# A change to a kernel

A Trainium2 kernel in Tile. Each change is traced through the code before it is run; then its result is given, and at the end why.

## The inputs

From the reference program:

~~~python
D_MODEL = 1024
BATCH = 1
SEQ = 1024
DEPTH = 2
CHUNK = 64
Q_BLOCK = 128
N_MIXERS = 2
ATTN_HEADS = 8
ATTN_HEAD_DIM = D_MODEL // (2 * ATTN_HEADS)
ATTN_V_DIM = 2 * ATTN_HEAD_DIM
ROPE_THETA = 10000.0
LAMBDA_STD = 0.1
D_RNN = D_MODEL
RG_BLOCK = 256
RG_HEADS = D_RNN // RG_BLOCK
CONV_WIDTH = 4
RG_C = 8.0
D_FF = 4 * D_MODEL
NORM_EPS = 1e-6
SUBLN_EPS = 1e-5
kernel_name = "hybrid_diffattn_rglru_streaming"
_first_inputs = setup_inputs
_narrow_inputs = setup_inputs
~~~

The reference program's inputs, by name, type and shape:

~~~text
x: float32 [1, 1024, 1024]
mix_norm_g: float32 [2, 1024]
mlp_norm_g: float32 [2, 1024]
attn_w_qkv: float32 [1, 1024, 3072]
attn_w_o: float32 [1, 1024, 1024]
attn_lq1: float32 [1, 64]
attn_lk1: float32 [1, 64]
attn_lq2: float32 [1, 64]
attn_lk2: float32 [1, 64]
attn_subln_g: float32 [1, 128]
rec_w_x: float32 [1, 1024, 1024]
rec_w_y: float32 [1, 1024, 1024]
rec_conv_w: float32 [1, 4, 1024]
rec_conv_b: float32 [1, 1024]
rec_w_a: float32 [1, 4, 256, 256]
rec_b_a: float32 [1, 1024]
rec_w_i: float32 [1, 4, 256, 256]
rec_b_i: float32 [1, 1024]
rec_lambda: float32 [1, 1024]
rec_w_o: float32 [1, 1024, 1024]
mlp_w1: float32 [2, 1024, 4096]
mlp_w2: float32 [2, 4096, 1024]
final_norm_g: float32 [1024]
~~~

## The kernel

This version passes the check below.

~~~python
import math
from contextlib import ExitStack
import numpy as np
import concourse.bass as bass
import concourse.tile as tile
from concourse import mybir
from concourse.masks import make_identity
F32 = mybir.dt.float32
F32R = mybir.dt.float32r
AF = mybir.ActivationFunctionType
ALU = mybir.AluOpType
AX = mybir.AxisListType
P = 128
D = 1024
S = 1024
NK = D // P
NT = S // P
H = 8
HD = 64
DFF = 4096
CH = 512
EPS = 1e-6
SUBLN_EPS = 1e-5
LAMBDA_INIT = 0.8 - 0.6 * math.exp(-0.3 * 0)
NEG = -3.0e38
def rope_tables():
    inv = np.float32(1.0) / np.power(10000.0, np.arange(0, HD, 2) / HD).astype(np.float32)
    ang = np.arange(S, dtype=np.float32)[:, None] * inv[None, :]
    cos = np.cos(ang.astype(np.float64)).astype(np.float32).T
    sin = np.sin(ang.astype(np.float64)).astype(np.float32).T
    c = np.concatenate([cos, cos, cos, cos], axis=0)
    s = np.concatenate([-sin, sin, -sin, sin], axis=0)
    return np.ascontiguousarray(c), np.ascontiguousarray(s)
class Trunk:
    def __init__(self, ctx, tc, ins, out):
        self.tc, self.nc, self.ins, self.out = tc, tc.nc, ins, out
        self.const = ctx.enter_context(tc.tile_pool(name="const", bufs=1))
        self.big = ctx.enter_context(tc.tile_pool(name="big", bufs=1))
        self.small = ctx.enter_context(tc.tile_pool(name="small", bufs=4))
        self.dram = ctx.enter_context(tc.tile_pool(name="dram", bufs=1, space=bass.MemoryType.DRAM))
        self.ps = ctx.enter_context(tc.tile_pool(name="ps", bufs=1, space=bass.MemoryType.PSUM))
        self.ps1 = ctx.enter_context(tc.tile_pool(name="ps1", bufs=2, space=bass.MemoryType.PSUM))
        self.n = 0
        self.turn = 0
        self.w_lo = None
    def t4(self, name, dt=F32, shape=(P, 1024), tag="T"):
        self.n += 1
        return self.big.tile(list(shape), dt, tag=tag, name=f"{name}_{self.n}", bufs=BUFS[tag])
    def raw(self, src, shape):
        t = self.t4("raw", F32, shape, "R")
        self.nc.sync.dma_start(out=t, in_=src)
        return t
    def sm(self, name, w, bufs=4):
        return self.small.tile([P, w], F32, tag=name, name=name, bufs=bufs)
    def acc2(self):
        self.n += 1
        return self.ps.tile([P, 1024], F32, tag="S", name=f"acc_{self.n}", bufs=2)
    def accg(self):
        self.n += 1
        return self.ps.tile([P, 512], F32, tag="G", name=f"acg_{self.n}", bufs=2)
    def acc1(self):
        self.n += 1
        return self.ps1.tile([P, 512], F32, tag="B", name=f"acb_{self.n}")
    def split(self, src, shape, name, tag="T", hi_eng=None, lo_eng=None):
        nc = self.nc
        hi = self.t4(name + "h", F32R, shape, tag)
        lo = self.t4(name + "l", F32R, shape, tag)
        if hi_eng is None:
            nc.scalar.activation(out=hi, in_=src, func=AF.Copy)
        else:
            hi_eng.tensor_copy(out=hi, in_=src)
        (lo_eng or nc.vector).tensor_tensor(out=lo, in0=src, in1=hi.bitcast(F32), op=ALU.subtract)
        return hi, lo
    def mm3(self, out, lh, ll, rh, rl, start, stop):
        mm = self.nc.tensor.matmul
        mm(out, lh, rh, start=start, stop=False)
        mm(out, lh, rl, start=False, stop=False)
        mm(out, ll, rh, start=False, stop=stop)
    def w_cols(self, w, c0):
        raw = self.raw(w[:, c0 : c0 + P].rearrange("(k p) m -> p k m", p=P), (P, NK, P))
        return self.split(raw, (P, NK, P), "w", "W", lo_eng=self.w_lo)
    def setup(self):
        nc, ins, c = self.nc, self.ins, self.const
        self.ident = c.tile([P, P], F32, name="ident")
        make_identity(nc, self.ident)
        self.ones = c.tile([P, 1], F32, name="ones")
        nc.vector.memset(self.ones, 1.0)
        self.mhalf = c.tile([P, NT], F32, name="mhalf")
        nc.vector.memset(self.mhalf, -0.5)
        warm = c.tile([P, 1], F32, name="warm")
        nc.scalar.activation(out=warm, in_=self.ones, func=AF.Square)
    def load_columns(self, names, part):
        nc, ins, c = self.nc, self.ins, self.const
        rows = self.t4("rows", F32, (P, P))
        at = 0
        for name in names:
            src = ins[name]
            src = src.rearrange("o a (k p) -> (o a k) p", p=P) if len(src.shape) == 3 else src.rearrange("a (k p) -> (a k) p", p=P)
            n = src.shape[0]
            nc.sync.dma_start(out=rows[at : at + n], in_=src)
            self.col[name] = (part, at)
            at += n
        ps = self.acc1()
        nc.tensor.transpose(ps[:, :at], rows[:at], self.ident[:at, :at])
        cols = c.tile([P, at], F32, name=f"cols{part}")
        nc.vector.tensor_copy(out=cols, in_=ps[:, :at])
        self.cols.append(cols)
    def vec(self, name, k, n=1):
        part, at = self.col[name]
        return self.cols[part][:, at + k : at + k + n]
    def lambda_full(self):
        nc, ins = self.nc, self.ins
        l4 = self.t4("l4", F32, (P, 4, HD))
        for i, n in enumerate(("attn_lq1", "attn_lk1", "attn_lq2", "attn_lk2")):
            nc.sync.dma_start(out=l4[:, i, :], in_=ins[n].to_broadcast([P, HD]))
        pr = self.t4("lpr", F32, (P, 2, HD))
        nc.vector.tensor_tensor(out=pr, in0=l4[:, 0::2, :], in1=l4[:, 1::2, :], op=ALU.mult)
        sm = self.sm("lsum", 2, 1)
        nc.vector.tensor_reduce(out=sm, in_=pr, axis=AX.X, op=ALU.add)
        base = self.sm("lbase", 2, 1)
        nc.vector.memset(base, math.e)
        ex = self.sm("lexp", 2, 1)
        nc.gpsimd.tensor_tensor(out=ex, in0=base, in1=sm, op=ALU.pow)
        self.neglam = self.const.tile([P, 1], F32, name="neglam")
        nc.vector.scalar_tensor_tensor(out=self.neglam, in0=ex[:, 1:2], scalar=LAMBDA_INIT, in1=ex[:, 0:1],
                                       op0=ALU.subtract, op1=ALU.subtract)
    def rsqrt_small(self, src, scale, eps, w):
        nc = self.nc
        ms = self.sm("ms", w)
        nc.vector.tensor_scalar(out=ms, in0=src, scalar1=scale, scalar2=eps, op0=ALU.mult, op1=ALU.add)
        r = self.sm("rstd", w)
        nc.gpsimd.tensor_tensor(out=r, in0=ms, in1=self.mhalf[:, :w], op=ALU.pow)
        return r
    def load_rows(self, t, tag):
        xt = self.t4("xt", tag=tag)
        self.nc.sync.dma_start(out=xt, in_=self.ins["x"][0][t * P : (t + 1) * P, :])
        return xt
    def turn_rows(self, t, xt):
        nc = self.nc
        ts = slice(t * P, (t + 1) * P)
        mid = self.t4("xm", F32, (P, 4, P))
        kept = self.t4("xk", F32, (P, NK, P))
        for half, ps in ((0, self.acc2()), (4, self.accg())):
            for k in range(4):
                nc.tensor.transpose(ps[:, k * P : (k + 1) * P], xt[:, (half + k) * P : (half + k + 1) * P], self.ident)
            for k in range(4):
                src, g = ps[:, k * P : (k + 1) * P], self.vec("mix_norm_g", half + k)
                hi, lo = self.xg[half + k][0][:, ts], self.xg[half + k][1][:, ts]
                if half == 0:
                    nc.vector.tensor_scalar(out=hi, in0=src, scalar1=g, scalar2=None, op0=ALU.mult)
                    nc.vector.scalar_tensor_tensor(out=lo, in0=src, scalar=g, in1=hi.bitcast(F32), op0=ALU.mult, op1=ALU.subtract)
                else:
                    m = mid[:, k, :]
                    nc.scalar.activation(out=m, in_=src, func=AF.Copy, scale=g)
                    nc.scalar.activation(out=hi, in_=m, func=AF.Copy)
                    nc.gpsimd.tensor_tensor(out=lo, in0=m, in1=hi.bitcast(F32), op=ALU.subtract)
            nc.vector.tensor_copy(out=kept[:, half : half + 4, :], in_=ps.rearrange("p (k c) -> p k c", c=P)[:, 0:4, :])
        nc.sync.dma_start(out=self.xT.rearrange("(k p) c -> p k c", p=P)[:, :, ts], in_=kept)
    def row_stats(self, t, xt):
        nc = self.nc
        sq = self.t4("xsq")
        nc.scalar.activation(out=sq, in_=xt, func=AF.Square, accum_out=self.ss[:, t : t + 1])
        ms = self.sm("ms", 1)
        nc.vector.tensor_scalar(out=ms, in0=self.ss[:, t : t + 1], scalar1=1.0 / D, scalar2=EPS, op0=ALU.mult, op1=ALU.add)
        nc.gpsimd.tensor_tensor(out=self.rs[:, t : t + 1], in0=ms, in1=self.mhalf[:, :1], op=ALU.pow)
    def scaled_split(self, src, col, hi, lo):
        nc = self.nc
        nc.scalar.activation(out=hi, in_=src, func=AF.Copy, scale=col)
        nc.vector.scalar_tensor_tensor(out=lo, in0=src, scalar=col, in1=hi.bitcast(F32), op0=ALU.mult, op1=ALU.subtract)
    def norm_begin(self):
        self.new_xg = [None] * NK
        self.ssacc = None
    def norm_block(self, k, x, gname, g0):
        nc = self.nc
        hi, lo = self.t4("xgh", F32R), self.t4("xgl", F32R)
        self.scaled_split(x, self.vec(gname, g0 + k), hi, lo)
        self.new_xg[k] = (hi, lo)
        if self.ssacc is None:
            self.ssacc = self.t4("ssacc")
            nc.scalar.activation(out=self.ssacc, in_=x, func=AF.Square)
        else:
            sq = self.t4("sq")
            nc.scalar.activation(out=sq, in_=x, func=AF.Square)
            nc.vector.tensor_tensor(out=self.ssacc, in0=self.ssacc, in1=sq, op=ALU.add)
    def spread(self, r):
        nc = self.nc
        rb = self.t4("rstdb")
        for half in range(2):
            pb = self.acc1()
            for j in range(4):
                t = half * 4 + j
                nc.tensor.matmul(pb[:, j * P : (j + 1) * P], r[:, t : t + 1].to_broadcast([P, P]), self.ident,
                                 start=True, stop=True)
            nc.scalar.activation(out=rb[:, half * CH : (half + 1) * CH], in_=pb, func=AF.Copy)
        return rb
    def norm_later(self):
        nc = self.nc
        ssacc = self.ssacc
        got = []
        def get():
            if not got:
                ps = self.acc1()
                for j in range(NT):
                    nc.tensor.matmul(ps[:, j : j + 1], ssacc[:, j * P : (j + 1) * P], self.ones, start=True, stop=True)
                got.append(self.spread(self.rsqrt_small(ps[:, :NT], 1.0 / D, EPS, NT)))
            return got[0]
        return get
    def gemm_steps(self, w, xs, sel, evict, tag=None):
        wh, wl = w
        n = len(xs)
        mm = self.nc.tensor.matmul
        if tag is None:
            self.turn += 1
            tag = "SSG"[self.turn % 3]
        if tag == "S":
            groups = [(self.acc2(), slice(0, S))]
        else:
            groups = [(self.accg(), slice(half * CH, (half + 1) * CH)) for half in range(2)]
        for ps, span in groups:
            parts = [(slice(c - span.start, c - span.start + CH), slice(c, c + CH)) for c in range(span.start, span.stop, CH)]
            for k, (xh, xl) in enumerate(xs):
                a, b = wh[:, k, sel], wl[:, k, sel]
                for pc, cs in parts:
                    mm(ps[:, pc], a, xh[:, cs], start=(k == 0), stop=False)
                    mm(ps[:, pc], a, xl[:, cs], start=False, stop=False)
                for pc, cs in parts:
                    mm(ps[:, pc], b, xh[:, cs], start=False, stop=(k == n - 1))
                if k == n - 1:
                    evict(span, ps)
                yield len(parts)
    def gemm_block(self, w, xs, sel, evict):
        for _ in self.gemm_steps(w, xs, sel, evict):
            pass
    def proj_block(self, w, c0, evict):
        self.gemm_block(self.w_cols(w, c0), self.xg, slice(0, P), evict)
    def load_and_project_v(self):
        nc, w = self.nc, self.ins["attn_w_qkv"][0]
        self.xg = [(self.t4("xgh", F32R), self.t4("xgl", F32R)) for _ in range(NK)]
        self.oT = [[self.dram.tile([P, S], F32, name=f"o{p}T{h}") for p in "hl"] for h in range(H - 1)]
        self.xT = self.dram.tile([D, S], F32, name="xT")
        self.ss = self.const.tile([P, NT], F32, name="ss0")
        self.rs = self.const.tile([P, NT], F32, name="rs0")
        self.v = []
        for c in range(2):
            parts = []
            if c == 0:
                rows = [self.load_rows(0, "T")]
            raws = []
            for k2 in range(NK // 2):
                if c == 0 and k2 == 3:
                    rows.append(self.load_rows(1, "T"))
                raws.append(self.raw(w[k2 * 256 : (k2 + 1) * 256, 2 * D + c * CH : 2 * D + (c + 1) * CH]
                                     .rearrange("(k p) m -> p k m", p=P), (P, 2, CH)))
            if c == 0:
                parts.append(self.split(raws[0], (P, 2, CH), "wv", lo_eng=nc.gpsimd))
                self.turn_rows(0, rows[0])
            for k2 in range(len(parts), NK // 2):
                parts.append(self.split(raws[k2], (P, 2, CH), "wv", lo_eng=nc.gpsimd if c else nc.vector))
            if c == 0:
                self.turn_rows(1, rows[1])
            vt = [self.t4("v", F32, (P, 2, CH)) for _ in range(NT // 2)]
            for t in range(NT):
                ts = slice(t * P, (t + 1) * P)
                ps = self.acc1()
                if c == 0 and t + 2 < NT:
                    rows.append(self.load_rows(t + 2, "R"))
                for k in range(NK):
                    wh, wl = parts[k // 2]
                    xh, xl = self.xg[k]
                    self.mm3(ps, xh[:, ts], xl[:, ts], wh[:, k % 2, :], wl[:, k % 2, :], k == 0, k == NK - 1)
                if c == 0:
                    if t + 2 < NT:
                        self.turn_rows(t + 2, rows[t + 2])
                    self.row_stats(t, rows[t])
                nc.scalar.activation(out=vt[t // 2][:, t % 2, :], in_=ps, func=AF.Copy, scale=self.rs[:, t : t + 1])
            self.v.append(vt)
    def load_rope(self):
        nc = self.nc
        cos, sin = rope_tables()
        self.cos, self.sin = self.t4("cos"), self.t4("sin")
        nc.sync.dma_start(out=self.cos, in_=nc.inline_tensor(cos, name="rope_cos").ap())
        nc.sync.dma_start(out=self.sin, in_=nc.inline_tensor(sin, name="rope_sin").ap())
        rb = self.spread(self.rs)
        nc.vector.tensor_tensor(out=self.cos, in0=self.cos, in1=rb, op=ALU.mult)
        nc.gpsimd.tensor_tensor(out=self.sin, in0=self.sin, in1=rb, op=ALU.mult)
    def swap_halves(self, q):
        sw = self.t4("sw")
        for d in range(4):
            s = d ^ 1
            self.nc.sync.dma_start(out=sw[d * 32 : d * 32 + 32], in_=q[s * 32 : s * 32 + 32])
        return sw
    def rope(self, q, sw, then):
        nc = self.nc
        self.idle.tensor_tensor(out=q, in0=q, in1=self.cos, op=ALU.mult)
        nc.gpsimd.tensor_tensor(out=sw, in0=sw, in1=self.sin, op=ALU.mult)
        def add():
            nc.vector.tensor_tensor(out=q, in0=q, in1=sw, op=ALU.add)
            then()
        self.later(R1, add)
    def stack_q(self, q):
        nc = self.nc
        qs = [self.t4("qs", F32R), self.t4("qs", F32R)]
        for c, (a, b) in enumerate(ROWS):
            nc.vector.tensor_copy(out=qs[c][a], in_=q[a])
        for c, (a, b) in enumerate(ROWS):
            self.idle.tensor_tensor(out=qs[c][b], in0=q[a], in1=qs[c][a].bitcast(F32), op=ALU.subtract)
        return qs
    def stack_k(self, k):
        nc = self.nc
        k1 = self.t4("k1", F32R)
        nc.vector.tensor_copy(out=k1, in_=k)
        k2 = [self.t4("k2", F32R), self.t4("k2", F32R)]
        for c, (a, b) in enumerate(ROWS):
            nc.vector.tensor_copy(out=k2[c][b], in_=k1[a].bitcast(F32))
        for c, (a, b) in enumerate(ROWS):
            self.idle.tensor_tensor(out=k2[c][a], in0=k[a], in1=k1[a].bitcast(F32), op=ALU.subtract)
        return k1, k2
    def proj_steps(self, h, kind, w, tag):
        t = self.t4(kind)
        scale = HD ** -0.5 if kind == "q" else 1.0
        def evict(cs, ps):
            self.nc.scalar.activation(out=t[:, cs], in_=ps, func=AF.Copy, scale=scale)
        yield from self.gemm_steps(w, self.xg, slice(0, P), evict, tag)
        sw = self.swap_halves(t)
        def stack():
            if kind == "q":
                self.qk[h][0] = self.stack_q(t)
            else:
                self.qk[h][1:] = self.stack_k(t)
        self.later(R0, lambda: self.rope(t, sw, stack))
    def scores(self, h, i):
        nc = self.nc
        n = (i + 1) * P
        qs, k1, k2 = self.qk[h]
        sums = self.sm("sums", 2)
        nmax = self.sm("nmax", 2)
        p = [self.t4("p"), self.t4("p")]
        cols = slice(i * P, (i + 1) * P)
        def products(c, out):
            rows = slice(c * HD, (c + 1) * HD)
            for c0 in range(0, n, CH):
                c1 = min(n, c0 + CH)
                nc.tensor.matmul(out[:, c0:c1], qs[c][:, cols], k2[c][:, c0:c1], start=True, stop=False)
                nc.tensor.matmul(out[:, c0:c1], qs[c][rows, cols], k1[rows, c0:c1], start=False, stop=True)
        def exps(c, src):
            nc.scalar.activation(out=p[c][:, :n], in_=src, func=AF.Exp, bias=nmax[:, c : c + 1],
                                 accum_out=sums[:, c : c + 1])
        if n <= CH:
            ps = self.acc2().rearrange("p (c n) -> p c n", c=2)
            for c in range(2):
                products(c, ps[:, c, :])
            nc.vector.memset(ps[0:64, :, n - 64 : n], NEG)
            nc.vector.tensor_reduce(out=nmax, in_=ps[:, :, :n], axis=AX.X, op=ALU.max, negate=True)
            second = lambda: exps(1, ps[:, 1, :n])
            exps(0, ps[:, 0, :n])
        else:
            pss = []
            for c in range(2):
                ps = self.acc2()
                products(c, ps)
                nc.vector.memset(ps[0:64, n - 64 : n], NEG)
                nc.vector.tensor_reduce(out=nmax[:, c : c + 1], in_=ps[:, :n], axis=AX.X, op=ALU.max, negate=True)
                pss.append(ps)
            second = lambda: exps(1, pss[1][:, :n])
            exps(0, pss[0][:, :n])
        return p, sums, second
    def combine(self, i, p, sums):
        nc = self.nc
        n = (i + 1) * P
        r = self.sm("rsum", 2, 8)
        nc.vector.reciprocal(out=r, in_=sums)
        f = self.sm("fac", 1)
        nc.vector.scalar_tensor_tensor(out=f, in0=sums[:, 0:1], scalar=r[:, 1:2], in1=self.neglam, op0=ALU.mult, op1=ALU.mult)
        nc.vector.scalar_tensor_tensor(out=p[0][:, :n], in0=p[1][:, :n], scalar=f, in1=p[0][:, :n], op0=ALU.mult, op1=ALU.add)
        return p[0], r
    def keys_first(self, i, a):
        nc = self.nc
        aT = self.t4("aT")
        outs = []
        for j0 in range(0, i + 1, 4):
            j1 = min(i + 1, j0 + 4)
            ps = self.acc1()
            for j in range(j0, j1):
                nc.tensor.transpose(ps[:, (j - j0) * P : (j - j0 + 1) * P], a[:, j * P : (j + 1) * P], self.ident)
            outs.append((aT[:, j0 * P : j1 * P], ps[:, : (j1 - j0) * P]))
        return aT, outs
    def weighted(self, h, i, aT, r, o4, ss):
        nc = self.nc
        ps = self.acc1()
        v = self.v[h // 4]
        e = slice((h % 4) * P, (h % 4 + 1) * P)
        for j in range(i + 1):
            nc.tensor.matmul(ps[:, :P], aT[:, j * P : (j + 1) * P], v[j // 2][:, j % 2, e], start=(j == 0), stop=(j == i))
        nc.scalar.activation(out=o4[:, i % 4, :], in_=ps[:, :P], func=AF.Copy, scale=r[:, 0:1])
        sq = self.sm("osq", P, 2)
        nc.scalar.activation(out=sq, in_=o4[:, i % 4, :], func=AF.Square, accum_out=ss[:, i % 4 : i % 4 + 1])
    def subln(self, o4, ss):
        r = self.rsqrt_small(ss, 1.0 / P, SUBLN_EPS, 4)
        self.nc.gpsimd.tensor_tensor(out=o4, in0=o4, in1=r[:, :, None].to_broadcast([P, 4, P]), op=ALU.mult)
    def turn_out(self, h, g, o4, o):
        nc = self.nc
        ps = self.acc1()
        for j in range(4):
            nc.tensor.transpose(ps[:, j * P : (j + 1) * P], o4[:, j, :], self.ident)
        cs = slice(g * CH, (g + 1) * CH)
        if o is not None:
            self.scaled_split(ps, self.g08, o[0][:, cs], o[1][:, cs])
        else:
            oh, ol = self.t4("oh", F32R, (P, CH)), self.t4("ol", F32R, (P, CH))
            self.scaled_split(ps, self.g08, oh, ol)
            for p, t in enumerate((oh, ol)):
                nc.sync.dma_start(out=self.oT[h][p][:, cs], in_=t.bitcast(F32))
    def later(self, us, fn):
        if self.slot is None:
            fn()
            return
        s = self.slot
        while us > 0:
            us -= 2.8 + 0.65 * ORDER[s % NT]
            s += 1
        self.tasks.setdefault(s, []).append(fn)
    def attention(self):
        nc, w = self.nc, self.ins["attn_w_qkv"][0]
        self.qk = [[None, None, None] for _ in range(H)]
        self.w_lo = nc.gpsimd
        o = [None] * H
        wo = self.ins["attn_w_o"][0]
        blocks = [(h, kind) for h in range(H) for kind in "qk"]
        def w_proj(b):
            h, kind = blocks[b]
            return self.w_cols(w, (D if kind == "k" else 0) + h * P)
        def halves(h):
            parts = []
            for p in range(2):
                t = self.t4("o", F32R)
                nc.sync.dma_start(out=t.bitcast(F32), in_=self.oT[h][p])
                parts.append(t)
            return parts
        def ahead(steps, at, box, load):
            for n, step in enumerate(steps):
                if n == at:
                    box.append(load())
                yield step
        def fills():
            box = [w_proj(2)]
            first = []
            for b in range(2, len(blocks)):
                load = (lambda: w_proj(b + 1)) if b + 1 < len(blocks) else (lambda: self.w_out(wo, 0, 4, 0))
                yield from ahead(self.proj_steps(*blocks[b], box.pop(0), "G"), 5, box, load)
            self.x = [self.t4("x") for _ in range(NK)]
            first = [halves(h) for h in range(4)]
            for m in range(NK):
                nc.sync.dma_start(out=self.x[m], in_=self.xT[m * P : (m + 1) * P, :])
            for m in range(NK):
                at = 3 if m % 2 == 1 and m < NK - 1 else -1
                wt = box[0] if m % 2 == 0 else box.pop(0)
                yield from ahead(self.out_block(first, wt, m, m % 2, None, "G"), at, box, lambda: self.w_out(wo, 0, 4, (m + 1) * P))
        self.slot = None
        self.idle = nc.vector
        for b in range(2):
            for _ in self.proj_steps(*blocks[b], w_proj(b), "S"):
                pass
        self.idle = nc.gpsimd
        fill = fills()
        done = 0
        def fill_to(n):
            nonlocal done
            while done < n:
                step = next(fill, None)
                if step is None:
                    break
                done += step
        rate = (FILL_TOTAL - FILL_LEAD - FILL_KEEP) / H
        fill_to(FILL_LEAD)
        self.tasks = {}
        work = {}
        LT, LW, LO = LAGS
        s = -1
        with self.tc.manual_schedule(engines={EPE, EACT, EDVE, EPOOL}):
            while s + 1 < H * NT or work or self.tasks:
                s += 1
                self.slot = s
                h, pos = divmod(s, NT)
                i = ORDER[pos]
                def run(part):
                    f = (sum(map(sum, FILL_PART[:pos])) + sum(FILL_PART[pos][:part])) / sum(map(sum, FILL_PART))
                    if h < H:
                        fill_to(FILL_LEAD + rate * (h + f))
                    else:
                        fill_to(FILL_TOTAL - FILL_KEEP + FILL_KEEP * (3 * pos + part) / (3 * LO))
                exp2 = None
                if h < H:
                    if pos == 0:
                        if h == H - 1:
                            o[h] = [self.t4("oh", F32R), self.t4("ol", F32R)]
                        o4 = [self.t4("o4", F32, (P, 4, P)) for _ in range(2)]
                        ss = [self.sm("oss", 4) for _ in range(2)]
                    p, sums, exp2 = self.scores(h, i)
                    work[s] = [h, i, p, sums, o4[i // 4], ss[i // 4]]
                for fn in self.tasks.pop(s, ()):
                    fn()
                assert s not in self.tasks
                if exp2:
                    exp2()
                run(1)
                if s - LW in work:
                    wk = work.pop(s - LW)
                    self.weighted(*wk)
                    if wk[1] % 4 == 3:
                        self.later(1, lambda wk=wk: self.subln(wk[4], wk[5]))
                        self.later(R2, lambda wk=wk: self.turn_out(wk[0], wk[1] // 4, wk[4], o[wk[0]]))
                run(2)
                if s - LT in work:
                    wk = work[s - LT]
                    wk[2], outs = self.keys_first(wk[1], wk[2])
                    for dst, src in outs:
                        nc.scalar.activation(out=dst, in_=src, func=AF.Copy)
                run(3)
                if s in work:
                    wk = work[s]
                    wk[2], wk[3] = self.combine(wk[1], wk[2], wk[3])
            for _ in fill:
                pass
        self.slot = None
        self.os = [halves(h) for h in range(4, H - 1)] + [o[H - 1]]
        self.w_lo = None
    def w_out(self, w, r0, nb, c0):
        width = 1024 // nb
        raw = self.raw(w[r0 : r0 + nb * P, c0 : c0 + width].rearrange("(k p) m -> p k m", p=P), (P, nb, width))
        return self.split(raw, (P, nb, width), "wo", "W", lo_eng=self.w_lo)
    def out_block(self, blocks, wt, m, j, done=None, tag=None):
        nc = self.nc
        def evict(cs, ps):
            nc.vector.tensor_tensor(out=self.x[m][:, cs], in0=self.x[m][:, cs], in1=ps, op=ALU.add)
        yield from self.gemm_steps(wt, blocks, slice(j * P, (j + 1) * P), evict, tag)
        if done is not None:
            done(m)
    def out_group(self, blocks, w, r0, done=None):
        nb = len(blocks)
        per = NK // nb
        for m in range(NK):
            if m % per == 0:
                wt = self.w_out(w, r0, nb, m * P)
            for _ in self.out_block(blocks, wt, m, m % per, done):
                pass
    def mlp_hidden(self, w1, c0, rb):
        nc = self.nc
        u = self.t4("u")
        def evict(cs, ps):
            nc.vector.scalar_tensor_tensor(out=u[:, cs], in0=ps, scalar=0.0, in1=rb()[:, cs], op0=ALU.max, op1=ALU.mult)
        self.proj_block(w1, c0, evict)
        hh, hl = self.t4("hh", F32R), self.t4("hl", F32R)
        nc.scalar.activation(out=hh, in_=u, func=AF.Square)
        nc.gpsimd.tensor_tensor(out=u, in0=u, in1=u, op=ALU.mult)
        nc.vector.tensor_tensor(out=hl, in0=u, in1=hh.bitcast(F32), op=ALU.subtract)
        return hh, hl
    def mlp(self, layer, done, last):
        nc = self.nc
        w1, w2 = self.ins["mlp_w1"][layer], self.ins["mlp_w2"][layer]
        NG = DFF // CH
        self.xg = self.new_xg
        rb = self.norm_later()
        prev = None
        for g in range(NG):
            hs = []
            for b in range(4):
                hs.append(self.mlp_hidden(w1, g * CH + b * P, rb))
            if prev is not None:
                self.out_group(prev, w2, (g - 1) * CH)
            prev = hs
        if last:
            self.final_group(prev, w2, (NG - 1) * CH)
        else:
            self.out_group(prev, w2, (NG - 1) * CH, done)
    def final_group(self, hs, w, r0):
        nc = self.nc
        gb = self.raw(self.ins["final_norm_g"][None, :].to_broadcast([P, D]), (P, D))
        ws = []
        for f in range(4):
            raw = self.raw(w[r0 + f * P : r0 + (f + 1) * P, :], (P, D))
            ws.append(self.split(raw, (P, D), "w2"))
        def turned(t):
            ps = self.acc2()
            for k in range(NK):
                nc.tensor.transpose(ps[:, k * P : (k + 1) * P], self.x[k][:, t * P : (t + 1) * P], self.ident)
            a = self.t4("xn")
            nc.scalar.activation(out=a, in_=ps, func=AF.Copy)
            return a
        xn = []
        for t in range(NT):
            ts = slice(t * P, (t + 1) * P)
            ps = self.acc2()
            for c in range(2):
                cs = slice(c * CH, (c + 1) * CH)
                for f in range(4):
                    self.mm3(ps[:, cs], hs[f][0][:, ts], hs[f][1][:, ts], ws[f][0][:, cs], ws[f][1][:, cs], f == 0, f == 3)
            if t == 0:
                xn.append(turned(0))
            if t + 1 < NT:
                xn.append(turned(t + 1))
            sq = self.t4("fsq")
            ss = self.sm("fss", 2)
            for c in range(2):
                cs = slice(c * CH, (c + 1) * CH)
                nc.vector.tensor_tensor(out=xn[t][:, cs], in0=xn[t][:, cs], in1=ps[:, cs], op=ALU.add)
                nc.scalar.activation(out=sq[:, cs], in_=xn[t][:, cs], func=AF.Square, accum_out=ss[:, c : c + 1])
            st = self.sm("fst", 1)
            nc.vector.tensor_tensor(out=st, in0=ss[:, 0:1], in1=ss[:, 1:2], op=ALU.add)
            r = self.rsqrt_small(st, 1.0 / D, EPS, 1)
            for c in range(2):
                cs = slice(c * CH, (c + 1) * CH)
                nc.vector.scalar_tensor_tensor(out=xn[t][:, cs], in0=xn[t][:, cs], scalar=r, in1=gb[:, cs], op0=ALU.mult, op1=ALU.mult)
                (nc.sync if c == 0 else nc.scalar).dma_start(out=self.out[0, ts, cs], in_=xn[t][:, cs])
    def rec_constants(self):
        nc = self.nc
        lam = self.vec("rec_lambda", 0, 8)
        neg = self.sm("rc_n", 8, 1)
        nc.vector.tensor_scalar(out=neg, in0=lam, scalar1=-1.0, scalar2=None, op0=ALU.mult)
        na = self.sm("rc_a", 8, 1)
        nc.vector.tensor_tensor(out=na, in0=lam, in1=neg, op=ALU.min)
        base = self.sm("rc_b", 8, 1)
        nc.vector.memset(base, math.e)
        e = self.sm("rc_e", 8, 1)
        nc.gpsimd.tensor_tensor(out=e, in0=base, in1=na, op=ALU.pow)
        d = self.sm("rc_d", 8, 1)
        nc.vector.tensor_scalar(out=d, in0=e, scalar1=2.0, scalar2=None, op0=ALU.add)
        nc.vector.reciprocal(out=d, in_=d)
        z = self.sm("rc_z", 8, 1)
        nc.vector.tensor_tensor(out=z, in0=e, in1=d, op=ALU.mult)
        z2 = self.sm("rc_z2", 8, 1)
        nc.vector.tensor_tensor(out=z2, in0=z, in1=z, op=ALU.mult)
        s = self.sm("rc_s", 8, 1)
        nc.vector.tensor_scalar(out=s, in0=z2, scalar1=1.0 / 21, scalar2=None, op0=ALU.mult)
        for m in range(19, 1, -2):
            nc.vector.scalar_tensor_tensor(out=s, in0=s, scalar=1.0 / m, in1=z2, op0=ALU.add, op1=ALU.mult)
        nc.vector.scalar_tensor_tensor(out=s, in0=s, scalar=1.0, in1=z, op0=ALU.add, op1=ALU.mult)
        mx = self.sm("rc_m", 8, 1)
        nc.vector.tensor_scalar(out=mx, in0=neg, scalar1=0.0, scalar2=4.0, op0=ALU.max, op1=ALU.mult)
        self.sp4 = self.const.tile([P, 8], F32, name="sp4")
        nc.vector.scalar_tensor_tensor(out=self.sp4, in0=s, scalar=8.0, in1=mx, op0=ALU.mult, op1=ALU.add)
        self.nsp8 = self.const.tile([P, 8], F32, name="nsp8")
        nc.vector.tensor_scalar(out=self.nsp8, in0=self.sp4, scalar1=-2.0, scalar2=None, op0=ALU.mult)
    def conv(self, wx, c, rb):
        nc = self.nc
        xp = self.t4("xp")
        def evict(cs, ps):
            nc.vector.tensor_tensor(out=xp[:, cs], in0=ps, in1=rb()[:, cs], op=ALU.mult)
        self.proj_block(wx, c * P, evict)
        xb = self.t4("xb")
        cw = lambda i: self.vec("rec_conv_w", i * 8 + c)
        nc.scalar.activation(out=xb, in_=xp, func=AF.Identity, scale=cw(3), bias=self.vec("rec_conv_b", c))
        for i in range(3):
            d = 3 - i
            nc.vector.scalar_tensor_tensor(out=xb[:, d:], in0=xp[:, : S - d], scalar=cw(i), in1=xb[:, d:],
                                           op0=ALU.mult, op1=ALU.add)
        return xb, self.split(xb, (P, S), "xb", lo_eng=nc.gpsimd)
    def gelu2(self, wy, c, rb):
        nc = self.nc
        y = self.t4("y")
        def evict(cs, ps):
            nc.vector.tensor_tensor(out=y[:, cs], in0=ps, in1=rb()[:, cs], op=ALU.mult)
        self.proj_block(wy, c * P, evict)
        t = self.t4("gt")
        nc.scalar.activation(out=t, in_=y, func=AF.Square)
        nc.gpsimd.tensor_scalar(out=t, in0=t, scalar1=0.044715, scalar2=1.0, op0=ALU.mult, op1=ALU.add)
        nc.gpsimd.tensor_tensor(out=t, in0=t, in1=y, op=ALU.mult)
        nc.scalar.activation(out=t, in_=t, func=AF.Tanh, scale=math.sqrt(2.0 / math.pi))
        nc.vector.scalar_tensor_tensor(out=y, in0=t, scalar=1.0, in1=y, op0=ALU.add, op1=ALU.mult)
        return y
    def gate(self, w, g, xs, sel, name, b):
        nc = self.nc
        t = self.t4(name)
        def evict(cs, ps):
            nc.scalar.activation(out=t[:, cs], in_=ps, func=AF.Sigmoid, bias=b)
        self.gemm_block((w[0][:, g], w[1][:, g]), xs, sel, evict)
        return t
    def lru(self, r, ig, c, xb):
        nc = self.nc
        T = self.t4("T")
        nc.scalar.activation(out=T, in_=r, func=AF.Tanh, scale=self.sp4[:, c : c + 1])
        nc.scalar.activation(out=r, in_=r, func=AF.Exp, scale=self.nsp8[:, c : c + 1])
        nc.gpsimd.tensor_scalar(out=r, in0=r, scalar1=0.5, scalar2=0.5, op0=ALU.mult, op1=ALU.add)
        w = self.t4("w")
        nc.vector.scalar_tensor_tensor(out=w, in0=T, scalar=1.0, in1=r, op0=ALU.add, op1=ALU.mult)
        nc.vector.scalar_tensor_tensor(out=w, in0=w, scalar=2.0, in1=r, op0=ALU.subtract, op1=ALU.mult)
        nc.scalar.activation(out=r, in_=T, func=AF.Sqrt, scale=4.0)
        nc.vector.scalar_tensor_tensor(out=T, in0=T, scalar=1.0, in1=w, op0=ALU.subtract, op1=ALU.mult)
        nc.gpsimd.tensor_tensor(out=ig, in0=ig, in1=xb, op=ALU.mult)
        nc.vector.scalar_tensor_tensor(out=r, in0=r, scalar=-1.0, in1=w, op0=ALU.mult, op1=ALU.mult)
        nc.vector.tensor_tensor(out=r, in0=r, in1=ig, op=ALU.mult)
        nc.vector.tensor_tensor_scan(out=w, data0=T, data1=r, initial=0.0, op0=ALU.mult, op1=ALU.add)
        return w
    def recurrent(self, done):
        nc, ins = self.nc, self.ins
        wx, wy, wo = ins["rec_w_x"][0], ins["rec_w_y"][0], ins["rec_w_o"][0]
        self.xg = self.new_xg
        self.w_lo = nc.gpsimd
        rb = self.norm_later()
        prev = None
        for n in range(4):
            rg = self.t4("raw", F32, (P, 2, 2, 256), "R")
            for gi, g in enumerate(("rec_w_a", "rec_w_i")):
                nc.sync.dma_start(out=rg[:, gi], in_=ins[g][0, n].rearrange("(k p) m -> p k m", p=P))
            wg = self.split(rg, (P, 2, 2, 256), "wg")
            xbs, xss, gates, hs = [], [], [], []
            for j in range(2):
                xb, xs = self.conv(wx, 2 * n + j, rb)
                xbs.append(xb)
                xss.append(xs)
            gates.append(self.gelu2(wy, 2 * n, rb))
            for j in range(2):
                c = 2 * n + j
                sel = slice(j * P, (j + 1) * P)
                r = self.gate(wg, 0, xss, sel, "r", self.vec("rec_b_a", c))
                ig = self.gate(wg, 1, xss, sel, "ig", self.vec("rec_b_i", c))
                hs.append(self.lru(r, ig, c, xbs[j]))
            gates.append(self.gelu2(wy, 2 * n + 1, rb))
            if prev is not None:
                self.out_group(prev, wo, (n - 1) * 256)
            prev = []
            for j in range(2):
                nc.vector.scalar_tensor_tensor(out=hs[j], in0=gates[j], scalar=0.5, in1=hs[j], op0=ALU.mult, op1=ALU.mult)
                prev.append(self.split(hs[j], (P, S), "ys", lo_eng=nc.gpsimd))
        self.out_group(prev, wo, 3 * 256, done)
        self.w_lo = None
    def run(self, ctx):
        nc, tc = self.nc, self.tc
        self.setup()
        self.col, self.cols = {}, []
        self.load_columns(("mix_norm_g",), 0)
        self.load_and_project_v()
        self.load_columns(("mlp_norm_g", "rec_conv_w", "rec_conv_b", "rec_b_a", "rec_b_i", "rec_lambda", "attn_subln_g"), 1)
        self.g08 = self.const.tile([P, 1], F32, name="g08")
        self.nc.vector.tensor_scalar(out=self.g08, in0=self.vec("attn_subln_g", 0), scalar1=1.0 - LAMBDA_INIT,
                                     scalar2=None, op0=ALU.mult)
        self.lambda_full()
        self.load_rope()
        self.rec_constants()
        self.attention()
        wo = self.ins["attn_w_o"][0]
        self.norm_begin()
        self.out_group(self.os, wo, 512, lambda m: self.norm_block(m, self.x[m], "mlp_norm_g", 0))
        def to_rec(m):
            if m == 0:
                self.norm_begin()
            self.norm_block(m, self.x[m], "mix_norm_g", 8)
        self.mlp(0, to_rec, False)
        def to_mlp(m):
            if m == 0:
                self.norm_begin()
            self.norm_block(m, self.x[m], "mlp_norm_g", 8)
        self.recurrent(to_mlp)
        self.mlp(1, None, True)
R0, R1, R2 = 8, 4, 9
LAGS = (1, 2, 4)
FILL_PART = [(1.7, 1.9, 0.55)] * 8
ORDER = (0, 4, 1, 5, 2, 6, 3, 7)
ROWS = ((slice(0, HD), slice(HD, P)), (slice(HD, P), slice(0, HD)))
EPE, EACT, EDVE, EPOOL = (getattr(mybir.EngineType, e) for e in ("PE", "Activation", "DVE", "Pool"))
FILL_TOTAL, FILL_LEAD, FILL_KEEP = 288, 28, 20
BUFS = {"R": 4, "W": 4, "T": 46}
_INS = ["x", "mix_norm_g", "mlp_norm_g", "attn_w_qkv", "attn_w_o", "attn_lq1", "attn_lk1", "attn_lq2", "attn_lk2",
        "attn_subln_g", "rec_w_x", "rec_w_y", "rec_conv_w", "rec_conv_b", "rec_w_a", "rec_b_a", "rec_w_i", "rec_b_i",
        "rec_lambda", "rec_w_o", "mlp_w1", "mlp_w2", "final_norm_g"]
def build(tc, ins, out):
    with ExitStack() as ctx:
        Trunk(ctx, tc, ins, out).run(ctx)
def kernel(**inputs):
    import concourse.bacc as bacc
    from concourse.bass_utils import run_bass_kernel_spmd
    nc = bacc.Bacc("TRN2", target_bir_lowering=False, num_devices=1, dynamic_dma_scratch_size=1024)
    arrays, ins = {}, {}
    for name in _INS:
        a = np.ascontiguousarray(inputs[name])
        arrays[f"in_{name}_dram"] = a
        ins[name] = nc.dram_tensor(f"in_{name}_dram", a.shape, mybir.dt.from_np(a.dtype), kind="ExternalInput").ap()
    out = nc.dram_tensor("out_dram", (1, S, D), F32, kind="ExternalOutput").ap()
    with tile.TileContext(nc, schedule_with_timeline_sim=True) as tc:
        build(tc, ins, out)
    r = run_bass_kernel_spmd(nc, [arrays], core_ids=[0])
    return r.results[0]["out_dram"]
~~~

## The check

Each version is built for the chip and then run in the instruction-level simulator with its race detector on. The run must end, and the outputs must be finite and agree with the reference within bounds. A version can fail by a data race, a semaphore race, a deadlock, NaN or inf, wrong values, a read of memory that it has not written, or a refusal by the build. The simulator fills memory that was never written with NaN and refuses most reads of bytes that still belong to an earlier tile. Tile gives a tile its slot at its first write; tiles of one tag take their slots in the order in which the code first writes them, while other ready work may be reordered; a deadlock over slots is found when the kernel is built.

## Change 1, to the kernel above

~~~diff
--- before.py
+++ after.py
@@ -406,10 +406,14 @@
         if o is not None:
             self.scaled_split(ps, self.g08, o[0][:, cs], o[1][:, cs])
         else:
-            oh, ol = self.t4("oh", F32R, (P, CH)), self.t4("ol", F32R, (P, CH))
-            self.scaled_split(ps, self.g08, oh, ol)
-            for p, t in enumerate((oh, ol)):
-                nc.sync.dma_start(out=self.oT[h][p][:, cs], in_=t.bitcast(F32))
+            t, both = self.t4("ot", F32, (P, CH)), self.t4("ohl", F32R, (P, 2, CH))
+            nc.scalar.activation(out=t, in_=ps, func=AF.Copy, scale=self.g08)
+            def parts():
+                nc.vector.tensor_copy(out=both[:, 0, :], in_=t)
+                nc.gpsimd.tensor_tensor(out=both[:, 1, :], in0=t, in1=both[:, 0, :].bitcast(F32), op=ALU.subtract)
+                for p in range(2):
+                    nc.sync.dma_start(out=self.oT[h][p][:, cs], in_=both[:, p, :].bitcast(F32))
+            self.later(R3, parts)
     def later(self, us, fn):
         if self.slot is None:
             fn()
@@ -436,6 +440,12 @@
                 nc.sync.dma_start(out=t.bitcast(F32), in_=self.oT[h][p])
                 parts.append(t)
             return parts
+        self.x = []
+        def get_x(n=NK):
+            while len(self.x) < n:
+                m = len(self.x)
+                self.x.append(self.t4("x"))
+                nc.sync.dma_start(out=self.x[m], in_=self.xT[m * P : (m + 1) * P, :])
         def ahead(steps, at, box, load):
             for n, step in enumerate(steps):
                 if n == at:
@@ -446,11 +456,14 @@
             first = []
             for b in range(2, len(blocks)):
                 load = (lambda: w_proj(b + 1)) if b + 1 < len(blocks) else (lambda: self.w_out(wo, 0, 4, 0))
+                if b in OLOAD:
+                    for h in OLOAD[b]:
+                        if h < 4:
+                            first.append(halves(h))
+                        else:
+                            get_x(h - 4)
                 yield from ahead(self.proj_steps(*blocks[b], box.pop(0), "G"), 5, box, load)
-            self.x = [self.t4("x") for _ in range(NK)]
-            first = [halves(h) for h in range(4)]
-            for m in range(NK):
-                nc.sync.dma_start(out=self.x[m], in_=self.xT[m * P : (m + 1) * P, :])
+            get_x()
             for m in range(NK):
                 at = 3 if m % 2 == 1 and m < NK - 1 else -1
                 wt = box[0] if m % 2 == 0 else box.pop(0)
@@ -751,13 +764,15 @@
             self.norm_block(m, self.x[m], "mlp_norm_g", 8)
         self.recurrent(to_mlp)
         self.mlp(1, None, True)
-R0, R1, R2 = 8, 4, 9
+R0, R1, R2 = (8, 4, 7)
+R3 = 2
 LAGS = (1, 2, 4)
-FILL_PART = [(1.7, 1.9, 0.55)] * 8
-ORDER = (0, 4, 1, 5, 2, 6, 3, 7)
+FILL_PART = [(0.7, 2.2, 1.29), (0.7, 2.2, 1.29), (0.7, 2.2, 1.29), (0.7, 2.2, 1.29), (0.7, 2.2, 1.29), (0.7, 2.2, 1.29), (0.7, 2.2, 1.29), (0.7, 2.2, 1.29)]
+ORDER = (4, 5, 6, 7, 0, 1, 2, 3)
 ROWS = ((slice(0, HD), slice(HD, P)), (slice(HD, P), slice(0, HD)))
 EPE, EACT, EDVE, EPOOL = (getattr(mybir.EngineType, e) for e in ("PE", "Activation", "DVE", "Pool"))
-FILL_TOTAL, FILL_LEAD, FILL_KEEP = 288, 28, 20
+FILL_TOTAL, FILL_LEAD, FILL_KEEP = (288, 28, 4)
+OLOAD = {13: (0, 1), 14: (2, 3), 15: (6,)}
 BUFS = {"R": 4, "W": 4, "T": 46}
 _INS = ["x", "mix_norm_g", "mlp_norm_g", "attn_w_qkv", "attn_w_o", "attn_lq1", "attn_lk1", "attn_lq2", "attn_lk2",
         "attn_subln_g", "rec_w_x", "rec_w_y", "rec_conv_w", "rec_conv_b", "rec_w_a", "rec_b_a", "rec_w_i", "rec_b_i",
~~~

### Trace

**Step 1. Hunks in order.**
- `turn_out`: for heads 0..6, `oh`/`ol` become `t` ("ot", 2 KiB) and `both` ("ohl", `(P, 2, CH)`, 4 KiB), tag T. The split and the two DMAs to `self.oT[h][p]` move into `parts`, deferred by `later(R3, ...)`.
- `attention`: `self.x = []` and `get_x(n)`, which loads x tiles (tag T) one by one.
- `fills`: `OLOAD` issues `halves(h)` (two T tiles each) or `get_x(h - 4)` before blocks 13, 14 and 15. The rest of x comes after block 15.
- Constants: R2 9→7, R3=2, FILL_PART, ORDER, FILL_KEEP 20→4, and `OLOAD = {13: (0, 1), 14: (2, 3), 15: (6,)}`. BUFS stays at T=46.

**Step 2. Operands of `parts`.** ACT reads PSUM and writes `t`. DVE copies SBUF to F32R. GpSimd subtracts with SBUF operands only, which meets the Trainium skill's PSUM page rule that GpSimd cannot touch PSUM. `both` is 2·512·4 = 4096 bytes per partition, equal to the existing T tile size. Both halves are written before the two DMAs read them. Legal.

**Step 3. Does ORDER still give complete groups?** With (4,5,6,7,0,1,2,3), i=7 is at pos 3 and i=3 at pos 7. Each is the last of its group, so `wk[1] % 4 == 3` fires after the four writes of that `o4`. `subln` lands one slot later. For head 3, group 0: s=31 is weighted at slot 33, and R2=7 loses 6.05 and then 6.7, so `turn_out` runs in slot 35, after `subln` in 34. This closes.

**Step 4. Is `oT[h]` written, in code order, before the early `halves(h)`?** The rate is (288−28−4)/8 = 32 steps per head. The parts add up to 4.19 per position, so fill targets are 28+32h+4·pos plus 0.668, 2.768 or 4. Block b begins at step 16(b−2)+1.
- Block 13: step 177, h=4, pos 5, slot 37.
- Block 14: step 193, h=5, pos 1, slot 41.
- Block 15: step 209, h=5, pos 5, slot 45.

Head 3's `parts`, from `turn_out` in 35 (ORDER[3]=7 costs 7.35), runs in slot 36. `halves(3)` is written at slot 41, later. The DRAM read is ordered behind its write. No unwritten read.

**Step 5. Do the T slots suffice?** Previously the eight halves and eight x tiles came after block 15, when the 16 `xg` tiles had had their last use. Now eight halves and two x come while `xg` is still needed by block 15. Tiles already written and still to be read at slot 45, when step 209 is reached:
- `xg`: 16, read until step 224.
- `v[1]`: 4. `v[0]` ended with head 3 in slot 33.
- `cos`, `sin`: 2, needed for head 7's rope.
- `halves(0..3)`: 8, read only by `out_block` after block 15.
- Head 5 `qs`, `k1`, `k2`: 5, read by scores through slot 47.
- Head 6: 5. Its q stack is in slot 41. Its k block ends at step 193, rope is in slot 43, stack in slot 44.
- Head 7 `q` tile: 1, first evicted at step 200, slot 42.
- Head 5 `o4[1]`: 1, first written in slot 42, read by `turn_out` in slot 47.

The sum is 42. Head 4's last `ot`/`ohl` went in slot 44, so they are not counted.

**Step 6. The slot-45 sequence.** `scores` adds `p[0]`, `p[1]` of s=45, with `p[0]` of s=44 and `aT` of s=43 still live: 46, exactly full. Then `run(1)` resumes the fill at step 209. `swap_halves` first-writes `sw`, and `get_x(2)` first-writes x0 and x1. These three must precede the next T tile in code order, `aT` for s=44.

Could slots free up without that `aT`?
- `weighted(43)` on PE frees `aT[43]`, which serves `sw`.
- `keys_first` transposes read `p[0]` of s=44 on PE and free it, which serves one x.
- `combine` of s=45 on DVE frees `p[1]`, which serves the other x.

Then 42 + `sw` + x0 + x1 + `p[0]` of 45 = 46, and `aT[44]` needs a 47th slot.

**Step 7. Does anything else release a slot?** `p[0]` of 45 goes with the transposes of slot 46. The code places those on PE after `weighted(44)`, which reads `aT[44]`. `o4[1]` goes with `turn_out` in slot 47, also after it. `sw` and the q tile go with the rope and stack in slots 48 and 49. The `xg` pairs go one by one from step 217 in slot 47 to step 224 in slot 48. Head 5's keys go with scores in slot 47, whose matmuls sit on PE behind `weighted(44)`. `manual_schedule(engines={EPE, EACT, EDVE, EPOOL})` appears to keep these four engines in written order, though its body is not printed. Every release lies behind the wait: a cycle.

**Step 8. Is the count sensitive to rounding or to the x tiles?** The slot-44 `run(3)` target is nominally 208. If rounding pulls step 209 into slot 44, the base of 42 plus `sw`, x0, x1 and `p[0]` of 45 is 46, and `p[1]` of 45 has no slot. The cycle remains.

Without x the next slot is worse: at slot 46 `o4[0]` is first written by `weighted(44)` and the head-7 `k` tile by step 216. That makes 42 + `sw` + `o4[0]` + `k` = 45, plus `p[0]` of 46 and `aT[45]` = 47. So the excess does not hang on one tile.

For comparison, the old code at the same place of an early head holds eight `v` tiles, no halves and no x. The comparable base is 16+8+2+10 = 36; with q, `sw`, two `o4` and four p/aT it is 44, under 46. The method agrees with a version that builds.

**Step 9. Remaining places.** `get_x()` fills x up to eight before `out_block` uses `self.x[m]`. `first` holds heads 0..3 in order. `later` inside a running task adds to a later slot, so `assert s not in self.tasks` holds. Values would be unchanged apart from rounding.

**Step 10. Forecast.** Indices, data order and operand rules close. The T pool does not: at slots 45 and 46 of `attention` the live tiles exceed 46, with every release behind the write that waits. A slot deadlock is expected when the kernel is built. The remaining doubt is how much freedom the manual schedule leaves.

Verdict before the run: it deadlocks (chance of passing: 12 in 100).

### Result

The version deadlocked.

~~~text
DeadlockException: Deadlock detected!
Tile raw_834_5246 (needed by I-5247, InstDMACopy from kernel.py::51) is waiting for a slot of tag 'R' of pool 'big' (bufs=4); all of that tag's slots are held by raw_644_4141, raw_707_4488, raw_745_4710, raw_790_4969.
Tile aT_638_4100 (needed by I-4103, InstActivation from kernel.py::530) is waiting for a slot of tag 'T' of pool 'big' (bufs=46); all of that tag's slots are held by cos_119_959, k1_530_3489, k1_621_3999, k2_531_3491, k2_532_3492, k2_622_4001, k2_623_4002, o4_570_3709, o_541_3562, o_542_3564, o_543_3566, o_544_3568, o_585_3802, o_586_3804, o_587_3806, o_588_3808, p_628_4056, q_589_3810, qs_495_3288, qs_496_3289, qs_582_3790, qs_583_3791, sin_120_960, sw_631_4067, v_103_718, v_104_719, v_105_720, v_106_721, x_632_4072, x_633_4074, xgh_11_97, xgh_13_99, xgh_15_101, xgh_17_103, xgh_3_89, xgh_5_91 [cut]
If the tiles on a line above must be live at the same time, raise bufs= for their tag or give some of them another tag.
  line 793, in kernel: with tile.TileContext(nc, schedule_with_timeline_sim=True) as tc:
~~~

## Trying a fix

Step 6 found it: `aT_638` is the aT of s=44, and the 46 listed holders, cut after `xgh_5_91`, include `sw_631`, `x_632` and `x_633`. Step 8 also asks for fewer halves, so `OLOAD` must hold three heads and no x while `xg` lives.

~~~diff
--- before.py
+++ after.py
@@ -464,4 +464,6 @@
                             get_x(h - 4)
                 yield from ahead(self.proj_steps(*blocks[b], box.pop(0), "G"), 5, box, load)
+            while len(first) < 4:
+                first.append(halves(len(first)))
             get_x()
             for m in range(NK):
@@ -773,5 +775,5 @@
 EPE, EACT, EDVE, EPOOL = (getattr(mybir.EngineType, e) for e in ("PE", "Activation", "DVE", "Pool"))
 FILL_TOTAL, FILL_LEAD, FILL_KEEP = (288, 28, 4)
-OLOAD = {13: (0, 1), 14: (2, 3), 15: (6,)}
+OLOAD = {13: (0, 1), 14: (2,)}
 BUFS = {"R": 4, "W": 4, "T": 46}
 _INS = ["x", "mix_norm_g", "mlp_norm_g", "attn_w_qkv", "attn_w_o", "attn_lq1", "attn_lk1", "attn_lq2", "attn_lk2",
~~~

Six halves leave 35 + 6 + 3 = 44 T tiles at the aT in slot 45. In slot 46, `o4[0]` and the head-7 `k` bring 37 + 6 + 3 = 46, exactly full, with every needed release earlier in code order. Head 3's halves and x come after step 224, where `xg` has freed 16. The risk is that zero margin, or a fault after slot 45 that the deadlock hid. Chance of passing: 84 in 100.

The patched version passed the check.

The run confirms that the patched version builds and keeps its values; it was not run on a chip. The patch cures the slot shortage. It gives up the early load of two x tiles and of head 3's halves; three heads stay early. "must hold three heads" is unproved: the part of the patch that moves head 3 was not tested alone.

## Why change 1 failed

The rule is the stated one: a slot is taken at first write, in code order within a tag, and a write that waits can hold back the releases it needs.

Before the change these lines were protected by their place: the eight halves and the x tiles were first written after block 15, when the `xg` tiles had had their last use.

On a chip. The build stops while the instructions are being ordered, so no program exists and nothing reaches a chip.

The trace in hindsight. The forecast was right. Steps 5 and 6 decided it, and the printed holders agree with them.

Step 8 is unproved where it says "So the excess does not hang on one tile", and the first try leaned on it. In slot 46 `run(2)` stops at step 215 (target 214.768), so the head-7 `k` is first written in `run(3)`, after `keys_first`. At `aT[45]` the count is 42 + `sw` + `o4[0]` + `p[0]` + `aT` = 46, once `combine` has freed `p[1]`: it fits.

The `k` tile is then the 47th. But PE can likely go on past that waiting evict to `weighted` of s=45 in slot 47, since the second `accg` buffer is free, and so release `aT[45]`.

Step 5's "ends at step 193" holds as it is used: the block's last matmuls are in step 192, but its `swap_halves` and `later` run in the call that gives step 193, in slot 41.

Step 7 guessed the effect of `manual_schedule`. The message is consistent with it, and the doubt in step 10 is settled.

To carry over. When a change moves loads or other first writes earlier in a tag with few spare slots, list every live tile of that tag at the new place and at the first writes after it, then check whether a first write that finds no slot must come before the releases it waits for.
